# A change to a kernel

A Trainium2 kernel in raw Bass. Each change is traced through the code before it is run; then its result is given, and at the end why.

## The inputs

From the reference program:

~~~python
D_MODEL = 1024
BATCH = 1
SEQ = 256
DEPTH = 2
HG_HEADS = 4
HG_W = D_MODEL // 4
HG_DK = HG_W // HG_HEADS
ML_HEADS = 4
ML_W = D_MODEL // 4
ML_DH = ML_W // ML_HEADS
FX_HEADS = 8
FX_W = D_MODEL // 2
FX_DH = FX_W // FX_HEADS
D_MIX = HG_W + ML_W + FX_W
SPLIT_SIZES = (HG_W, HG_W, HG_W, HG_W, ML_W, ML_W, ML_W, ML_HEADS, ML_HEADS, ML_W, FX_W, FX_W, FX_W, FX_HEADS)
D_IN = 4 * HG_W + 4 * ML_W + 2 * ML_HEADS + 3 * FX_W + FX_HEADS
CONV_K = 4
CHUNK = 64
Q_BLOCK = 128
D_FF = ((8 * D_MODEL // 3 + 127) // 128) * 128
N_EXPERTS = 8
TOP_K = 2
D_FF_EXPERT = 7 * D_MODEL // 2
EXPERT_BLOCK = 256
N_DENSE = (DEPTH + 1) // 2
N_MOE = DEPTH // 2
EPS = 1e-6
kernel_name = "hymba_style_hgrn2_mlstm_fox_moe"
_drawn_inputs = setup_inputs
def setup_inputs(seed: int = 0) -> dict:
    key = jax.random.key(seed)
    ks = jax.random.split(key, 24)
    f32 = jnp.float32
    def nrm(k, shape, scale):
        return jax.random.normal(k, shape, f32) * scale
    return {
        "x": nrm(ks[0], (BATCH, SEQ, D_MODEL), 1.0),
        "attn_norm": 1.0 + nrm(ks[1], (DEPTH, D_MODEL), 0.02),
        "w_in": nrm(ks[2], (DEPTH, D_MODEL, D_IN), D_MODEL ** -0.5),
        "hgrn_lb": nrm(ks[3], (DEPTH, HG_W), 0.5),
        "hgrn_norm": 1.0 + nrm(ks[4], (DEPTH, HG_W), 0.02),
        "mlstm_conv": nrm(ks[5], (DEPTH, CONV_K, 2 * ML_W), CONV_K ** -0.5),
        "mlstm_b_i": nrm(ks[6], (DEPTH, ML_HEADS), 0.1),
        "mlstm_b_f": jnp.linspace(3.0, 6.0, ML_HEADS, dtype=f32)[None, :] + nrm(ks[7], (DEPTH, ML_HEADS), 0.1),
        "mlstm_norm": 1.0 + nrm(ks[8], (DEPTH, ML_W), 0.02),
        "fox_b_f": jnp.linspace(1.0, 6.0, FX_HEADS, dtype=f32)[None, :] + nrm(ks[9], (DEPTH, FX_HEADS), 0.1),
        "w_out": nrm(ks[10], (DEPTH, D_MIX, D_MODEL), D_MIX ** -0.5),
        "ffn_norm": 1.0 + nrm(ks[11], (DEPTH, D_MODEL), 0.02),
        "dense_w_gate": nrm(ks[12], (N_DENSE, D_MODEL, D_FF), D_MODEL ** -0.5),
        "dense_w_up": nrm(ks[13], (N_DENSE, D_MODEL, D_FF), D_MODEL ** -0.5),
        "dense_w_down": nrm(ks[14], (N_DENSE, D_FF, D_MODEL), D_FF ** -0.5),
        "router": nrm(ks[15], (N_MOE, D_MODEL, N_EXPERTS), D_MODEL ** -0.5),
        "moe_w_gate": nrm(ks[16], (N_MOE, N_EXPERTS, D_MODEL, D_FF_EXPERT), D_MODEL ** -0.5),
        "moe_w_up": nrm(ks[17], (N_MOE, N_EXPERTS, D_MODEL, D_FF_EXPERT), D_MODEL ** -0.5),
        "moe_w_down": nrm(ks[18], (N_MOE, N_EXPERTS, D_FF_EXPERT, D_MODEL), D_FF_EXPERT ** -0.5),
        "final_norm": 1.0 + nrm(ks[19], (D_MODEL,), 0.02),
    }
def setup_inputs(seed=0):
    import zlib
    import numpy as np
    out = dict(_drawn_inputs(seed))
    spreads = {}
    factors = {'hgrn_norm': 7.991,
     'mlstm_b_i': 64.0,
     'mlstm_norm': 4.786,
     'final_norm': 22.561,
     'ffn_norm': 2.864}
    for name, (base, spread) in spreads.items():
        noise = np.random.default_rng([zlib.crc32(name.encode()), seed]).standard_normal(out[name].shape)
        drawn = base * np.exp(spread * noise) if base else spread * noise
        out[name] = __import__('jax').numpy.asarray(drawn.astype(out[name].dtype))
    for name, factor in factors.items():
        out[name] = (out[name] * factor).astype(out[name].dtype)
    return out
~~~

## The kernel

This version passes the check below. Parts that the changes do not touch are left out, as marked.

~~~python
from contextlib import ExitStack
import concourse.bass as bass
from concourse import mybir
P = 128
F32 = mybir.dt.float32
F32R = mybir.dt.float32r
I32 = mybir.dt.int32
ALU = mybir.AluOpType
ACT = mybir.ActivationFunctionType
AX = mybir.AxisListType
EPS = 1e-6
BIG = 1e30
BANK = 512
def kernel_body(nc, x, attn_norm, w_in, hgrn_lb, hgrn_norm, mlstm_conv, mlstm_b_i,
                             mlstm_b_f, mlstm_norm, fox_b_f, w_out, ffn_norm, dense_w_gate,
                             dense_w_up, dense_w_down, router, moe_w_gate, moe_w_up, moe_w_down,
                             final_norm, out):
    _, SEQ, D = x.shape
    DEPTH = w_in.shape[0]
    T = SEQ // P
    KD = D // P
    HW = hgrn_norm.shape[1]
    FW = D - 2 * HW
    DH = 64
    NH = HW // DH
    NFH = FW // DH
# ... lines 27 to 31 left out
    assert (T, KD, HW, FW, DEPTH, NE, CK) == (2, 8, 256, 512, 2, 8, 4)
# ... lines 33 to 40 left out
    SLABS = [[(HF0, HW), (HQ0, HW)], [(MQ0, 2 * HW)], [(FQ0, FW)], [(FK0, FW)], [(FV0, FW)],
             [(MV0, HW), (MO0, HW)], [(HI0, 2 * HW)]]
    FEATURE_MAJOR = [True, True, True, True, False, False, False]
    NHALF = 2 * len(SLABS)
    STEPS = NHALF - 2
# ... lines 46 to 50 left out
    ECH = [(c, BANK) for c in range(0, FE, BANK)]
# ... lines 52 to 77 left out
    with ExitStack() as ctx:
        def sb(name, shape, dt=F32):
            return ctx.enter_context(nc.sbuf_tensor(name, shape, dt))
        def sem(name):
            return ctx.enter_context(nc.semaphore(name))
        ps = [ctx.enter_context(nc.psum_tensor(f"bank{i}", [P, BANK], F32)) for i in range(8)]
        X = sb("X", [P, T, D])
# ... lines 85 to 89 left out
        def phase(which, name, shape, dt=F32):
# ... lines 91 to 111 left out
        FZ, TMP, LS, NK = (XNf[:, i * 512:(i + 1) * 512] for i in range(4))
# ... lines 113 to 138 left out
        PICK = sb("PICK", [P, NFH], F32R)
# ... lines 140 to 144 left out
        GB = sb("GB", [P, DEPTH, 16])
        HNG = sb("HNG", [P, DEPTH, 2 * HW])
        WG = sb("WG", [P, DEPTH, KD, 16])
# ... lines 148 to 150 left out
        st = sb("st", [P, 2 * DEPTH + 1, 2, T])
        GA = sb("GA", [P, 4, T, 16])
# ... lines 153 to 160 left out
        PCa = PC[:, 0:16].rearrange("p (l c) -> p l c", l=DEPTH)
        PCf = PC[:, 16:32].rearrange("p (l c) -> p l c", l=DEPTH)
        PCc = PC[:, 32:64].rearrange("p (l j c) -> p l j c", l=DEPTH, j=CK)
        PCl = PC[:, 64:68].rearrange("p (l c) -> p l c", l=DEPTH)
# ... lines 165 to 179 left out
        egain = phase("experts", "egain", [P, D])
        xeh = phase("experts", "xeh", [P, KD, P], F32R)
        xel = phase("experts", "xel", [P, KD, P], F32R)
        sil = phase("experts", "sil", [P, 2, BANK])
        hid = phase("experts", "hid", [P, 2, BANK])
        hdh = phase("experts", "hdh", [P, 2, BANK], F32R)
        hdl = phase("experts", "hdl", [P, 2, BANK], F32R)
        tokens = phase("experts", "tokens", [P, D])
        results = phase("experts", "results", [P, D])
        selS = phase("experts", "selS", [P, T, P])
        places = phase("experts", "places", [P, 2, T])
        placei = phase("experts", "placei", [P, 2, T], I32)
        first_slot = phase("experts", "first_slot", [P, T])
        gathered = raw[:, :, :].rearrange("p r n -> p (r n)")[:, 0:2 * T * D].rearrange("p (c t d) -> p c t d", c=2, t=T)
        fgain = hT[:, 0:4, :].rearrange("p a b -> p (a b)")
        iota = phase("experts", "iota", [P, P])
        cidx = sb("cidx", [P, 2, 16])
        RT = phase("experts", "RT", [P, 12, 16])
        RV = sb("RV", [P, 8, T])
        OH = phase("experts", "OH", [P, 2, 256])
        JB = sb("JB", [P, 5, 16])
        jobs = sb("jobs", [P, 32], I32)
        routed = nc.dram_tensor("routed", [MAXJOBS + 2, P, D], F32, kind="Internal").ap()
        s_x = sem("x_loaded")
        s_rows = sem("gain_rows_loaded")
        s_par = sem("gate_params_loaded")
        s_hg = sem("head_gains_loaded")
        s_rw = sem("router_loaded")
        w_loaded = [sem(f"slot{i}_loaded") for i in range(RING)]
        raw_loaded = [sem(f"raw{i}_loaded") for i in range(RAW)]
        s_fg = sem("final_gain_loaded")
        s_out = sem("out_stored")
        s_cst = sem("consts_ready")
        s_prT = sem("param_rows_turned")
        s_pc = sem("param_cols_ready")
        s_lb = sem("lower_bound_steps")
        s_lba = sem("lower_bound_logs")
        s_ss = sem("square_sums")
        s_rms0 = sem("mean_squares")
        s_rms = sem("inv_rms")
        s_xn = sem("normalised")
        s_xt = sem("normalised_turned")
        s_hT = sem("hT_ready")
        s_res = sem("residual_added")
        s_gp = sem("gates_product")
        s_gv = sem("gate_values")
        s_ga = sem("gate_logs")
# ... lines 227 to 237 left out
        s_pe = sem("projection_evacuated")
        s_h1 = sem("hgrn_gate_logs")
        s_h2 = sem("hgrn_gate_sums")
# ... lines 241 to 336 left out
            return NPC * j + q + 1 + SPLIT
        def half_columns(u, h):
            w = ring[:, slot_of[u] * SLOT:(slot_of[u] + 1) * SLOT].rearrange("p (k n) -> p k n", k=KD)
            return w[:, :, h * SEQ:(h + 1) * SEQ]
        def block_weights(i):
            c, b = i // 4, i % 4
            n = DCH[c][1]
            views = []
            for r in range(3):
                at = slot_of[DENSE0 + 3 * c + r] * SLOT
                w = dring[:, at:at + KD * n]
                if r < 2:
                    views.append(w.rearrange("p (k n) -> p k n", k=KD)[:, :, b * P:(b + 1) * P])
                else:
                    views.append(w[:, b * D:(b + 1) * D])
            return views
        consts = []
        NPAR = 16 * 5 * DEPTH
        RT_CHOSEN = 13
        RT_DIFF = RT_CHOSEN + 1
# ... lines 357 to 373 stand in the diff
            released = {}
            def claim(u, s):
                before = [v for v in range(u) if slot_of[v] == s]
                if before:
                    sp.wait_ge(*released[before[-1]])
                if s >= MIX and u < unit_base[1] and not before:
                    sp.wait_ge(s_pp, NHALF)
                return s
            def columns(u, w, pieces):
                s, at = claim(u, slot_of[u]), 0
                wr = w.rearrange("(k p) n -> p k n", p=P)
                total = sum(n for _, n in pieces)
                for c0, n in pieces:
                    sp.dma_start(slot(u, KD, total)[:, :, at:at + n], wr[:, :, c0:c0 + n])\
                        .then_inc(w_loaded[s], LOADED // len(pieces))
                    at += n
            def rows(u, w, r0, n):
                s = claim(u, slot_of[u])
                sp.dma_start(slot(u, n // P, D), w[r0:r0 + n, :].rearrange("(j p) n -> p j n", p=P))\
                    .then_inc(w_loaded[s], LOADED)
            for l in range(DEPTH):
                u = unit_base[l]
                for i, pieces in enumerate(SLABS):
# ... lines 397 to 402 stand in the diff
                        sp.dma_start(RW[:, :, :], router[0].rearrange("(k p) e -> p k e", p=P)).then_inc(s_rw, 16)
                u += len(SLABS)
                for n in range(2):
                    columns(u + n, w_out[l], [(n * BANK, BANK)])
                    released[u + n] = (s_wo, 4 * l + 2 * n + 2)
                u += 2
                if l == 0:
                    for c0, n in DCH:
                        columns(u, dense_w_gate[0], [(c0, n)])
                        columns(u + 1, dense_w_up[0], [(c0, n)])
                        rows(u + 2, dense_w_down[0], c0, n)
                        if c0 == 0:
                            sp.wait_ge(s_pad, 1)
                        for b in range(c0 // BANK, MAXJOBS + 2, len(DCH)):
                            sp.dma_start(routed[b].rearrange("p (k n) -> p k n", n=P),
                                         MM[:, P:2 * P].unsqueeze(1).to_broadcast([P, KD, P])).then_inc(s_zero, 16)
                        blocks = (c0 + n) // P
                        released[u] = released[u + 1] = (s_gul, blocks)
                        released[u + 2] = (s_dwl, blocks)
                        u += 3
            def job(j, e):
                for q, (kind, c, h) in enumerate(ORDER):
                    c0, n = ECH[c]
                    if q == STORE_AT:
                        sp.wait_ge(s_yh, 2 * j + 2)
                        sp.dma_start(routed[bass.ds(j, 1), :, :].rearrange("o p d -> p (o d)"), results[:, :])\
                            .then_inc(s_st, 16)
                    if q == 20:
                        if isinstance(j, int):
                            sp.wait_ge(s_sent, 16 * 2 * T)
                        sp.wait_ge(s_gx, 2 * j + 2)
                        sp.dma_start(tokens[:, :], routed[bass.ds(j + 2, 1), :, :].rearrange("o p d -> p (o d)"))\
                            .then_inc(s_tok, 16)
                    if isinstance(j, int) and q == 4:
                        sp.wait_ge(s_res, 12)
                        sp.dma_start(egain[:, :], ffn_norm[DEPTH - 1:DEPTH, :].to_broadcast([P, D])).then_inc(s_eg0, 16)
                    if q >= RAW or not isinstance(j, int):
                        sp.wait_ge(s_lo, nth_piece(j, q - RAW))
                    else:
                        if q < 2 * MIX:
                            claim(UNITS, q // 2)
                        else:
                            sp.wait_ge(s_pp, NHALF * DEPTH)
                    if kind == "down":
                        m = n // 2
                        src = moe_w_down[0, bass.ds(e, 1), c0 + h * m:c0 + (h + 1) * m, :]
                        k = m // P
                    else:
                        m = D // 2
                        w = moe_w_gate if kind == "gate" else moe_w_up
                        src = w[0, bass.ds(e, 1), h * m:(h + 1) * m, c0:c0 + n]
                        k = m // P
                    sp.dma_start(raw[:, q % RAW, :].rearrange("p (k n) -> p k n", k=k),
                                 src.rearrange("o (k p) n -> p (o k) n", p=P)).then_inc(raw_loaded[q % RAW], 16)
            job(0, 0)
            sp.wait_ge(s_jl, 1)
            njobs = sp.value_load(jobs[0:1, 16:17], min_val=2, max_val=MAXJOBS)
            with sp.Fori(1, njobs) as j:
                e = sp.value_load(jobs[0:1, bass.ds(j, 1)], min_val=0, max_val=NE - 1)
                job(j, e)
            sp.wait_ge(s_yh, 2 * njobs + 2)
            sp.dma_start(routed[bass.ds(njobs, 1), :, :].rearrange("o p d -> p (o d)"), results[:, :])\
                .then_inc(s_last, 16)
            sp.wait_ge(s_lg, 1)
            sp.dma_start(fgain, final_norm.rearrange("(a d) -> a d", a=1).to_broadcast([P, D])).then_inc(s_fg, 16)
            for t in range(T):
                sp.wait_ge(s_fin, t + 1)
                sp.dma_start(out[0, t * P:(t + 1) * P, :], XN[:, t, :]).then_inc(s_out, 16)
            sp.wait_ge(s_out, 16 * T)
        @block.gpsimd
        def _(pool):
# ... lines 474 to 482 left out
            def inv_rms(i):
                pool.wait_ge(s_ss, 2 * i + 2)
                pool.tensor_scalar(st[:, i, 1, :], st[:, i, 0, :], 1.0 / D, EPS, ALU.mult, ALU.add).then_inc(s_rms0, 1)
# ... lines 486 to 494 left out
            done(pool.memset(G2f[:, 2 * P:2 * P + NFH], 0.0))
            select(G2f[:, 2 * P:2 * P + NFH], ALU.not_equal, [[-1, NFH]], 0, 1, 1.0)
            select(G2f[:, 2 * P:2 * P + NFH], ALU.not_equal, [[-1, NFH]], -32, 1, 1.0)
            pool.wait_ge(s_cst, n[0])
            done(pool.tensor_copy(NM[:, :], G2f[:, 0:2 * P]))
            done(pool.tensor_copy(PICK[:, :], G2f[:, 2 * P:2 * P + NFH]))
# ... lines 501 to 523 left out
            for l in range(DEPTH):
# ... lines 525 to 533 left out
                for k in range(1, LEVELS):
# ... lines 535 to 538 left out
                    elif l:
# ... lines 540 to 542 left out
                pool.tensor_scalar(G2[:, :, NH:, :], G2[:, :, NH:, :], 0.5, 0.5, ALU.mult, ALU.add).then_inc(s_g2, 1)
                pool.wait_ge(s_g2, 2 * l + 1)
                pool.wait_ge(s_hg, 16 * 2 * DEPTH)
                g2 = G2[:, :, :, :].rearrange("p t h d -> p t (h d)")
                pool.tensor_tensor(g2, g2, HNG[:, l, :].unsqueeze(1).to_broadcast([P, T, 2 * HW]), ALU.mult).then_inc(s_g2, 1)
                for t in range(T):
                    pool.wait_ge(s_hs, T * l + t + 1)
                    pool.tensor_scalar(hs[:, 1, t, :], hs[:, 0, t, :], 1.0 / DH, EPS, ALU.mult, ALU.add).then_inc(s_hr0, 1)
# ... lines 551 to 554 left out
            pool.iota(iota[:, :], [[1, P]], base=0, channel_multiplier=0,
                      allow_small_or_imprecise_dtypes=True).then_inc(s_iota, 1)
            for t in range(T):
                pool.wait_ge(s_xt, 4 * (2 * DEPTH - 1) + 2 * t + 2)
                pool.tensor_tensor(XN[:, t, :], XN[:, t, :], egain[:, :], ALU.mult).then_inc(s_xg, 1)
            pool.wait_ge(s_zero, 16 * (MAXJOBS + 2))
            pool.wait_ge(s_place, 1)
            pool.wait_ge(s_xg, T)
            for c in range(2):
                for t in range(T):
                    pool.indirect_dma_start(routed.rearrange("b p d -> (b p) d"),
                                            bass.IndirectOffsetOnAxis(ap=placei[:, c, t:t + 1], axis=0),
                                            XN[:, t, :], None).then_inc(s_sent, 16)
            pool.wait_ge(s_last, 16)
            for t in range(T):
                for c in range(2):
                    pool.indirect_dma_start(gathered[:, c, t, :], None, routed.rearrange("b p d -> (b p) d"),
                                            bass.IndirectOffsetOnAxis(ap=placei[:, c, t:t + 1], axis=0))\
                        .then_inc(s_back[t], 16)
            inv_rms(2 * DEPTH)
        NCONST = consts[0]
# ... lines 576 to 586 stand in the diff
            def evacuate(l, i):
                act.wait_ge(s_pp, NHALF * l + i + 1)
                b = ps[i % 2]
                two = b[:, :].rearrange("p (c t) -> p c t", c=2)
                t = i % 2
                if i == 0:
                    act.copy(FZ, b[:, :]).then_inc(s_pe, 1)
                elif i == 1:
                    act.copy(HQ[:, :], b[:, :]).then_inc(s_pe, 1)
                elif i in (2, 3):
                    act.wait_ge(s_pad, l + 1)
                    act.copy(MR[:, 2 * t:2 * t + 2, CK - 1:], two).then_inc(s_pe, 1)
                elif i in (4, 5):
                    act.mul(FQ[:, 2 * t:2 * t + 2, :], two, SCALE).then_inc(s_pe, 1)
                elif i in (6, 7):
                    act.copy(FK[:, 2 * t:2 * t + 2, :], two).then_inc(s_pe, 1)
                elif i in (8, 9):
                    act.copy(FV[:, :, 256 * t:256 * t + 256], two).then_inc(s_pe, 1)
                else:
                    dst = (VM[:, :, :, 0:DH], G2[:, :, NH:, :],
                           HV[:, :, :].rearrange("p t (h d) -> p t h d", h=NH), G2[:, :, 0:NH, :])[i - 10]
                    act.copy(dst, b[:, :].rearrange("p (t h d) -> p t h d", t=T, h=NH)).then_inc(s_pe, 1)
                if i + 2 < NHALF:
                    weights_high(l, i + 2)
            def weights_high(l, i):
                u = unit_base[l] + i // 2
                act.wait_ge(w_loaded[slot_of[u]], LOADED * turn_of[u])
                act.copy(winh[:, i % 2, :, :], half_columns(u, i % 2)).then_inc(s_wih, 1)
            def turned_high(l, dst, n):
                for b in range(4):
                    t, c = b // 2, 4 * (b % 2)
                    act.wait_ge(s_hT, n + b + 1)
                    act.copy(dst[:, c:c + 4, t * P:(t + 1) * P], hT[:, c:c + 4, t * P:(t + 1) * P]).then_inc(s_hTh, 1)
            def log1p_exp_neg_abs(dst, src, s, v, bias=None):
                if bias is None:
                    act.activation(dst, src, ACT.Abs).then_inc(s, 1)
                else:
                    for c in range(2):
                        ins = act.activation(dst[:, 256 * c:256 * c + 256], src[:, 256 * c:256 * c + 256], ACT.Abs,
                                             bias=bias[:, c:c + 1])
                    ins.then_inc(s, 1)
                act.wait_ge(s, v + 1)
                act.activation(dst, dst, ACT.Exp, scale=-1.0).then_inc(s, 1)
                act.wait_ge(s, v + 2)
                act.activation(dst, dst, ACT.Ln, bias=1.0).then_inc(s, 1)
# ... lines 632 to 637 left out
                    for c in range(n):
                        ins = act.activation(PP[g % 2][:, (p * n + c) * w:(p * n + c + 1) * w], ps[4 + p][:, c * w:(c + 1) * w],
                                             ACT.Exp, bias=nmx[:, g, p * n + c:p * n + c + 1],
                                             accum_out=rs[:, g, 0, p * n + c:p * n + c + 1])
                ins.then_inc(s_ex, 1)
            def attn_turned(l, g, p):
                act.wait_ge(s_tp, 6 * l + 2 * g + p + 1)
                if g:
                    act.wait_ge(s_pv, 3 * l + g)
                act.copy(PT[:, p * 512:p * 512 + 512], ps[6][:, :]).then_inc(s_te, 1)
            def attn_out(l, g):
                act.wait_ge(s_pv, 3 * l + g + 1)
                if g == 0:
                    act.copy(mixT[:, 4:8, 0:P], ps[7][:, :].rearrange("p (c t) -> p c t", c=4)).then_inc(s_fo, 1)
                else:
                    act.copy(mixT[:, 2 + 2 * g:4 + 2 * g, P:SEQ],
                             ps[7][:, 0:256].rearrange("p (c t) -> p c t", c=2)).then_inc(s_fo, 1)
            for l in range(DEPTH):
                act.preload_act_table_set("natural_log_exp_and_others")
                square_sums(2 * l)
# ... lines 658 to 675 stand in the diff
                    act.activation(HK[:, :], NK, ACT.Exp, scale=-1.0).then_inc(s_hk, 1)
                else:
                    for c in range(2):
                        ins = act.activation(HK[:, 256 * c:256 * c + 256], NK[:, 256 * c:256 * c + 256], ACT.Exp,
                                             scale=-1.0, bias=LB[:, 3, c:c + 1])
                    ins.then_inc(s_hk, 1)
                    log1p_exp_neg_abs(TMP, LS, s_h1, h1 + 3, bias=LB[:, 4, :])
                for k in range(STEPS):
                    if 1 <= k < LEVELS:
                        act.wait_ge(s_d0, (LEVELS - 1) * l + k)
                        act.activation(DX[:, k % 2, :], DX[:, k % 2, :], ACT.Abs).then_inc(s_dxa, 1)
                        act.wait_ge(s_dxa, (LEVELS - 1) * l + k)
                        act.activation(DX[:, k % 2, :], DX[:, k % 2, :], ACT.Exp, scale=-1.0).then_inc(s_dx, 1)
                    if k >= 8 and k - 8 < 3:
                        attn_exp(l, k - 8)
                    if 9 <= k:
                        attn_turned(l, k - 9, 1)
                    evacuate(l, k + 2)
                    if k == 4:
                        act.wait_ge(s_m, l + 1)
                        act.activation(em[:, :, :], bb[:, :, :], ACT.Exp, scale=-1.0).then_inc(s_em, 1)
                    if k == 6:
                        act.wait_ge(s_cc, l + 1)
                        act.wait_ge(s_ctz, l + 1)
                        act.copy(CT[0:NFH, :], ps[7][0:NFH, 0:SEQ]).then_inc(s_cth, 1)
# ... lines 701 to 709 left out
                act.wait_ge(s_pe, NHALF * (l + 1))
# ... lines 711 to 800 left out
            square_sums(2 * DEPTH)
        @block.vector
        def _(dve):
            def bc(ap, shape):
                return ap.to_broadcast(shape)
            def normalise(i):
                dve.wait_ge(s_rms, i + 1)
                for t in range(T):
                    dve.tensor_scalar(XN[:, t, :], X[:, t, :], st[:, i, 1, t:t + 1], None, ALU.mult).then_inc(s_xn, 1)
            def turned(i, gain):
                for b in range(4):
                    t, c = b // 2, 4 * (b % 2)
                    dve.wait_ge(s_xt, 4 * i + b + 1)
                    dve.tensor_tensor(hT[:, c:c + 4, t * P:(t + 1) * P], ps[b][:, :].rearrange("p (c t) -> p c t", c=4),
                                      bc(gain[:, c:c + 4].unsqueeze(2), [P, 4, P]), ALU.mult).then_inc(s_hT, 1)
            def turned_low(high_, low_, n):
                for b in range(4):
# ... lines 818 to 820 left out
                    dve.tensor_tensor(low_[v], hT[v], high_[v].bitcast(F32), ALU.subtract).then_inc(s_hTl, 1)
            def gate_up_low(i):
                for r, w in enumerate(block_weights(i)[0:2]):
                    dve.wait_ge(s_guh, 2 * i + r + 1)
                    ins = dve.tensor_tensor(gul[:, i % 2, r, :, :], w, guh[:, i % 2, r, :, :].bitcast(F32), ALU.subtract)
                ins.then_inc(s_gul, 1)
            def weights_low(l, i):
                dve.wait_ge(s_wih, NHALF * l + i + 1)
                dve.tensor_tensor(winl[:, i % 2, :, :], half_columns(unit_base[l] + i // 2, i % 2),
                                  winh[:, i % 2, :, :].bitcast(F32), ALU.subtract).then_inc(s_wil, 1)
            def add_residual(ready):
                for n in range(2):
                    for t in range(T):
                        ready(n, t)
                        xs = X[:, t, n * BANK:(n + 1) * BANK]
                        dve.tensor_tensor(xs, xs, ps[4 + 2 * n + t][:, :], ALU.add).then_inc(s_res, 1)
            def level_difference(l, k):
                if k >= 3:
                    dve.wait_ge(s_kd, (LEVELS - 1) * l + k - 2)
                elif l:
                    dve.wait_ge(s_kd, (LEVELS - 1) * l)
                d = DX[:, k % 2, :]
                if k < 8:
                    v, h = halves(B[:, :], k), 2 ** (k - 1)
                    dve.tensor_tensor(halves(d, k), v, bc(v[:, :, h - 1:h], [P, 512 // (2 * h), 2 * h]), ALU.subtract)\
                        .then_inc(s_d0, 1)
                else:
                    v = B[:, :].rearrange("p (c t s) -> p c t s", c=2, t=T)
                    w = d.rearrange("p (c t s) -> p c t s", c=2, t=T)
                    dve.tensor_tensor(w[:, :, 0, :], v[:, :, 0, :], bc(v[:, :, 0, P - 1:P], [P, 2, P]), ALU.subtract)
# ... lines 851 to 867 left out
            def attn_max(l, g):
                n, w = (4, P) if g == 0 else (2, SEQ)
                dve.wait_ge(s_S, 3 * l + g + 1)
                for p in range(2):
                    ins = dve.tensor_reduce(nmx[:, g, p * n:(p + 1) * n], ps[4 + p][:, :].rearrange("p (c s) -> p c s", c=n),
                                            AX.X, ALU.max)
# ... lines 874 to 883 left out
            def convolve(l, j):
                dve.wait_ge(s_pe, NHALF * l + 4)
# ... lines 886 to 888 left out
                for c in range(4):
# ... lines 890 to 892 left out
                    else:
                        ins = dve.scalar_tensor_tensor(out=MC[:, c, :], in0=MR[:, c, j:j + SEQ], scalar=w,
                                                       in1=MC[:, c, :], op0=ALU.mult, op1=ALU.add)
                    ins.then_inc(s_cv, 1)
            def lower_bound():
                dve.wait_ge(s_lba, 3)
                dve.wait_ge(s_lb, 1)
                dve.scalar_tensor_tensor(out=LB[:, 2, :], in0=LB[:, 0, :], scalar=0.0, in1=LB[:, 1, :],
                                         op0=ALU.min, op1=ALU.subtract).then_inc(s_lb, 1)
                dve.scalar_tensor_tensor(out=LBT[:, 0, :], in0=LB[:, 0, :], scalar=0.0, in1=LB[:, 1, :],
                                         op0=ALU.max, op1=ALU.add).then_inc(s_lb, 1)
                dve.wait_ge(s_lb, 3)
                dve.tensor_scalar(LB[:, 3, :], LBT[:, 0, :], -1.0, None, ALU.mult).then_inc(s_lb, 1)
                dve.wait_ge(s_lb, 4)
                dve.tensor_tensor(LB[:, 4, :], LB[:, 3, :], LB[:, 2, :], ALU.subtract).then_inc(s_lb, 1)
            dve.wait_ge(s_prT, 1)
            dve.tensor_copy(PC[:, :], ps[6][:, 0:68]).then_inc(s_pc, 1)
            dve.wait_ge(s_pc, 1)
            dve.tensor_tensor(LB[:, 0, :], PCl[:, 1, :], PCl[:, 0, :], ALU.subtract).then_inc(s_lb, 1)
            for l in range(DEPTH):
                normalise(2 * l)
                if l:
                    weights_low(l, 0)
                turned(2 * l, PCa[:, l, :])
                turned_low(hTh, hTl, 8 * l)
                if not l:
                    weights_low(l, 0)
# ... lines 920 to 925 stand in the diff
                                  bc(GB[:, l, :].unsqueeze(1), [P, T, 16]), ALU.add).then_inc(s_gv, 1)
                dve.wait_ge(s_gv, l + 1)
                dve.wait_ge(s_ga, 3 * l + 3)
                dve.scalar_tensor_tensor(out=GA[:, 1, :, :], in0=GA[:, 0, :, :], scalar=0.0, in1=GA[:, 3, :, :],
# ... lines 930 to 941 stand in the diff
                dve.tensor_copy(bb[:, :, :], cb).then_inc(s_a, 1)
                lf = LS
                if l:
                    dve.wait_ge(s_h2, h2 + 2)
                    dve.wait_ge(s_lb, 5)
                    for c in range(2):
                        dve.tensor_scalar(FZ[:, 256 * c:256 * c + 256], LS[:, 256 * c:256 * c + 256], LB[:, 3, c:c + 1],
                                          LB[:, 2, c:c + 1], ALU.add, ALU.max).then_inc(s_h2, 1)
                    weights_low(l, 3)
                    dve.wait_ge(s_h2, h2 + 4)
                    dve.wait_ge(s_h1, 9)
                    dve.tensor_tensor(LF[:, :], FZ, TMP, ALU.add).then_inc(s_h2, 1)
                    lf = LF[:, :]
                    dve.wait_ge(s_h2, h2 + 5)
                else:
                    dve.wait_ge(s_h2, 2)
                dve.wait_ge(s_cst, NCONST)
                for c in range(4):
                    v = slice(c * P, (c + 1) * P)
                    dve.tensor_tensor_scan(B[:, v], lf[:, v], MM[:, P:2 * P], 0.0, ALU.add, ALU.add).then_inc(s_b, 1)
                dve.wait_ge(s_b, 4 * l + 4)
                if not l:
                    weights_low(l, 3)
                level_difference(l, 1)
                for k in range(STEPS):
# ... lines 967 to 978 left out
                    if k == 4:
                        dve.wait_ge(s_gi, l + 1)
                        dve.wait_ge(s_a, 2 * l + 2)
                        dve.tensor_tensor(bb[:, :, :], bb[:, :, :], ps[7][:, 400:408].rearrange("p (t h) -> p t h", t=T),
                                          ALU.add).then_inc(s_m, 1)
                    if k == 6:
                        dve.wait_ge(s_gb, l + 1)
                        dve.wait_ge(s_cv, 4 * CK * (l + 1))
                        for h in range(NH):
                            g = ps[4 + h // 2][:, (h % 2) * SEQ:(h % 2 + 1) * SEQ]
                            dve.scalar_tensor_tensor(out=E[:, h // 2, h % 2, 0:SEQ], in0=g, scalar=aa[:, 0, h:h + 1],
                                                     in1=MM[:, :], op0=ALU.add, op1=ALU.min).then_inc(s_e0, 1)
                            dve.scalar_tensor_tensor(out=E[:, h // 2, h % 2, SEQ:], in0=g[:, P:], scalar=aa[:, 1, h:h + 1],
                                                     in1=MM[:, 0:P], op0=ALU.add, op1=ALU.min).then_inc(s_e0, 1)
                    if k == 7:
                        dve.wait_ge(s_cth, l + 1)
                        dve.tensor_tensor(CT[32:32 + NFH, :], ps[7][0:NFH, 0:SEQ], CT[0:NFH, :].bitcast(F32),
                                          ALU.subtract).then_inc(s_ctl, 1)
# ... lines 997 to 1006 left out
                    if k + 4 < NHALF:
                        weights_low(l, k + 4)
# ... lines 1009 to 1024 left out
                for t in range(T):
                    dve.wait_ge(s_sq, T * l + t + 1)
                    dve.tensor_reduce(hs[:, 0, t, :], SQ[:, t, :, :], AX.X, ALU.add).then_inc(s_hs, 1)
# ... lines 1028 to 1042 left out
                if l == 0:
                    turned_low(dTh, dTl, 4)
                    gate_up_low(1)
                    for i in range(NB):
                        dve.wait_ge(s_dwh, i + 1)
                        dve.tensor_tensor(dwl[:, i % 2, :], block_weights(i)[2], dwh[:, i % 2, :].bitcast(F32),
                                          ALU.subtract).then_inc(s_dwl, 1)
# ... lines 1050 to 1052 left out
                        dve.tensor_tensor(HTl[:, i % 2, :], HT[i % 4], HTh[:, i % 2, :].bitcast(F32), ALU.subtract)\
# ... lines 1054 to 1057 left out
            def piece_low(j, q):
                dve.wait_ge(s_hi, nth_piece(j, q))
                dve.tensor_tensor(low[:, q % SPLIT, :], raw[:, q % RAW, :], high[:, q % SPLIT, :].bitcast(F32),
                                  ALU.subtract).then_inc(s_lo, 1)
# ... lines 1062 to 1074 left out
            def top(src, eq, cs, first, v):
                then(dve.tensor_reduce(v, row(src), AX.X, ALU.max))
                then(dve.tensor_tensor(row(eq), row(src), bc(v.unsqueeze(2), [P, T, NE]), ALU.is_equal))
                for t in range(T):
                    then(dve.tensor_tensor_scan(row(cs)[:, t, :], row(eq)[:, t, :], MM[:, P:P + NE], 0.0, ALU.add, ALU.add))
# ... lines 1080 to 1084 left out
            then(dve.scalar_tensor_tensor(out=RT[:, 4, :], in0=RT[:, 3, :], scalar=-BIG, in1=RT[:, 0, :],
                                          op0=ALU.mult, op1=ALU.add))
            top(4, 5, 6, 7, RV[:, 1, :])
            then(dve.tensor_tensor(RT[:, 10, :], RT[:, 3, :], RT[:, 7, :], ALU.add))
            assert step[0] == RT_CHOSEN
            then(dve.tensor_tensor(RV[:, 2, :], RV[:, 1, :], RV[:, 0, :], ALU.subtract))
# ... lines 1091 to 1095 left out
            then(dve.tensor_scalar(first_slot[:, :], first_slot[:, :], -1.0, None, ALU.add))
# ... lines 1097 to 1101 left out
            then(dve.tensor_tensor_scan(JB[:, 1, :], JB[:, 0, :], MM[:, P:P + 16], 0.0, ALU.add, ALU.add))
# ... lines 1103 to 1106 left out
            def by_job(dst, src):
                then(dve.tensor_tensor(oh[1], oh[0], bc(src.unsqueeze(1), full), ALU.mult))
                then(dve.tensor_reduce(dst, oh[1], AX.X, ALU.add))
# ... lines 1110 to 1112 left out
            dve.tensor_scalar(jobs[:, 17:18], JB[:, 1, 15:16], -1.0, None, ALU.add).then_inc(s_jl, 1)
            dve.wait_ge(s_rx, 1)
            then(dve.tensor_scalar(RV[:, 4, :], RV[:, 3, :], 1.0, None, ALU.add))
# ... lines 1116 to 1118 left out
            then(dve.tensor_scalar(JB[:, 3, 0:NE], starts, float(P), -1.0, ALU.mult, ALU.add))
            then(dve.tensor_tensor(row(8), rank, bc(JB[:, 3, 0:NE].unsqueeze(1), [P, T, NE]), ALU.add))
            for c, chosen in enumerate((3, 7)):
                then(dve.tensor_tensor(row(9), row(8), row(chosen), ALU.mult))
                then(dve.tensor_reduce(places[:, c, :], row(9), AX.X, ALU.add))
            dve.tensor_copy(placei[:, :, :], places[:, :, :]).then_inc(s_place, 1)
            def tokens_low(j, banks=(0, 1)):
                for b in banks:
                    dve.wait_ge(s_xh, 2 * j + b + 1)
                    dve.tensor_tensor(xel[:, 4 * b:4 * b + 4, :], ps[2 + b][:, :].rearrange("p (c s) -> p c s", c=4),
                                      xeh[:, 4 * b:4 * b + 4, :].bitcast(F32), ALU.subtract).then_inc(s_xl, 1)
            def add_results(t):
                dve.wait_ge(s_back[t], 32)
                for c in range(2):
                    for n in range(2):
                        if c:
                            dve.wait_ge(s_ca, 4 * t + n + 1)
                        xs, v = X[:, t, n * BANK:(n + 1) * BANK], slice(n * BANK, (n + 1) * BANK)
                        dve.scalar_tensor_tensor(out=xs, in0=gathered[:, c, t, v], scalar=RV[:, 5 + c, t:t + 1], in1=xs,
                                                 op0=ALU.mult, op1=ALU.add).then_inc(s_ca, 1)
            def hidden_low(j, c):
                dve.wait_ge(s_hh, NCH * j + c + 1)
                dve.tensor_tensor(hdl[:, c % 2, :], ps[6][:, :], hdh[:, c % 2, :].bitcast(F32), ALU.subtract).then_inc(s_hl, 1)
# ... lines 1142 to 1171 left out
            dve.wait_ge(s_rms, 2 * DEPTH + 1)
            dve.wait_ge(s_fg, 16)
            for t in range(T):
                dve.scalar_tensor_tensor(out=XN[:, t, :], in0=X[:, t, :], scalar=st[:, 2 * DEPTH, 1, t:t + 1], in1=fgain,
                                         op0=ALU.mult, op1=ALU.mult).then_inc(s_fin, 1)
        @block.tensor
        def _(pe):
# ... lines 1179 to 1182 left out
            def turn(i):
                for b in range(4):
                    t, c0 = b // 2, 4 * (b % 2)
                    pe.wait_ge(s_xn, 2 * i + t + 1)
                    for c in range(4):
                        ins = pe.transpose(ps[b][:, c * P:(c + 1) * P], XN[:, t, (c0 + c) * P:(c0 + c + 1) * P], ident[:, :])
# ... lines 1189 to 1192 left out
            def project(l, i, between=None):
                s = i // 2
                pe.wait_ge(s_hTl, 8 * l + 4)
                pe.wait_ge(s_wil, NHALF * l + i + 1)
                if i >= 2:
                    pe.wait_ge(s_pe, NHALF * l + i - 1)
                b, wh, wl = ps[i % 2], winh[:, i % 2, :, :], winl[:, i % 2, :, :]
                for f in range(2):
                    o, v = b[:, f * SEQ:(f + 1) * SEQ], slice(f * P, (f + 1) * P)
                    for k in range(KD):
                        if FEATURE_MAJOR[s]:
                            ins = three(o, wh[:, k, v], wl[:, k, v], hTh[:, k, :], hTl[:, k, :], k == 0, k == KD - 1)
                        else:
                            ins = three(o, hTh[:, k, v], hTl[:, k, v], wh[:, k, :], wl[:, k, :], k == 0, k == KD - 1)
                    if f == 0 and between is not None:
                        between()
                ins.then_inc(s_pp, 1)
# ... lines 1210 to 1232 left out
            def attn_scores(l, g):
                if g == 0:
                    pe.wait_ge(s_e0, 8 * (l + 1))
                    pe.wait_ge(s_pe, NHALF * l + 8)
# ... lines 1237 to 1239 left out
                heads = range(NFH) if g == 0 else range(4 * (g - 1), 4 * g)
                n, w, qt = (4, P, 0) if g == 0 else (2, SEQ, 1)
                for p in range(2):
                    pe.matmul(ps[4 + p][:, :].rearrange("q (c s) -> q c s", c=n), identr[:, :],
                              NM[:, 2 * P - w:].unsqueeze(1).to_broadcast([P, n, w]), start=True, stop=False,
                              skip_group_check=True)
                for h in heads:
                    at = (h // 2 * w) % BANK
                    pe.matmul(ps[4 + h % 2][:, at:at + w], PICK[:, h:h + 1].to_broadcast([P, P]), CT[:, 0:w],
# ... lines 1249 to 1261 left out
                    v = (4 * p + b) * P
                    ins = pe.transpose(ps[6][:, b * P:(b + 1) * P], PP[g % 2][:, v:v + P], ident[:, :])
                ins.then_inc(s_tp, 1)
            def attn_apply(l, g):
                pe.wait_ge(s_te, 6 * l + 2 * g + 2)
                pe.wait_ge(s_pe, NHALF * l + 10)
                pe.wait_ge(s_em, l + 1)
                if g:
                    pe.wait_ge(s_fo, 3 * l + g)
                heads = range(NFH) if g == 0 else range(4 * (g - 1), 4 * g)
                for h in heads:
                    p, c = h % 2, h // 2 if g == 0 else (h // 2) % 2
                    o = ps[7][DH * p:DH * p + DH, c * P:(c + 1) * P]
                    tiles = 1 if g == 0 else T
                    for t in range(tiles):
                        b = 4 * p + (c if g == 0 else 2 * c + t)
                        ins = pe.matmul(o, FV[:, t, h * DH:(h + 1) * DH], PT[:, b * P:(b + 1) * P],
                                        start=(t == 0), stop=(t == tiles - 1))
                ins.then_inc(s_pv, 1)
            pe.wait_ge(s_cst, 2)
            pe.wait_ge(s_rows, 16 * 4)
# ... lines 1283 to 1296 stand in the diff
                pe.matmul(ps[7][:, 32:36], UO[:, 0:P], GA[:, 1, 0, NH:2 * NH], start=True, stop=True)
                pe.matmul(ps[7][:, 36:40], UO[:, P:2 * P], GA[:, 1, 0, NH:2 * NH], start=True, stop=False)
                pe.matmul(ps[7][:, 36:40], UO[:, 0:P], GA[:, 1, 1, NH:2 * NH], start=False, stop=True).then_inc(s_cb, 1)
                for k in range(STEPS):
                    if k == 1:
                        pe.wait_ge(s_a, 2 * l + 2)
                        for t in range(T):
                            ins = pe.transpose(ps[7][0:NH, 64 + t * P:64 + (t + 1) * P], aa[:, t, :], ident[:, :])
                        ins.then_inc(s_aT, 1)
                    project(l, k + 2, (lambda: attn_turn(l, k - 9, 1)) if k >= 9 else None)
                    if k == 3:
                        pe.wait_ge(s_g, T * (l + 1))
                        for t in range(T):
                            ins = pe.transpose(ps[7][:, 400 + t * NH:400 + (t + 1) * NH], gT[:, t * P:(t + 1) * P], ident[0:NH, 0:NH])
                        ins.then_inc(s_gi, 1)
                        for h in range(NH):
                            ins = pe.matmul(ps[4 + h // 2][:, (h % 2) * SEQ:(h % 2 + 1) * SEQ], SEL[:, h, :], gT[:, :],
                                            start=True, stop=True)
                        ins.then_inc(s_gb, 1)
                    if k == 5:
                        pe.wait_ge(s_ls, 2 * l + 2)
                        pe.wait_ge(s_m, l + 1)
                        pe.matmul(ps[7][0:NFH, 0:P], GA[:, 2, 0, 2 * NH:], UO[:, 0:P], start=True, stop=True)
                        pe.matmul(ps[7][0:NFH, P:SEQ], GA[:, 2, 0, 2 * NH:], UO[:, P:], start=True, stop=False)
                        pe.matmul(ps[7][0:NFH, P:SEQ], GA[:, 2, 1, 2 * NH:], UO[:, 0:P], start=False, stop=True).then_inc(s_cc, 1)
# ... lines 1322 to 1343 left out
                pe.wait_ge(s_pe, NHALF * (l + 1))
# ... lines 1345 to 1382 left out
                if l == DEPTH - 1:
# ... lines 1384 to 1412 left out
            for t in range(T):
                pe.wait_ge(s_hT, 4 * (2 * DEPTH - 1) + 2 * t + 2)
# ... lines 1415 to 1445 left out
            with pe.Fori(0, njobs) as j:
# ... lines 1447 to 1453 left out
                for q, (kind, c, h) in enumerate(ORDER):
# ... lines 1455 to 1457 left out
                    if (kind, h) == ("gate", 0):
                        if c == 0:
                            pe.wait_ge(s_xl, 2 * j + 1)
                        elif c >= 2:
# ... lines 1462 to 1487 left out
_INS = ['x', 'attn_norm', 'w_in', 'hgrn_lb', 'hgrn_norm', 'mlstm_conv', 'mlstm_b_i', 'mlstm_b_f', 'mlstm_norm',
        'fox_b_f', 'w_out', 'ffn_norm', 'dense_w_gate', 'dense_w_up', 'dense_w_down', 'router', 'moe_w_gate',
# ... lines 1490 to 1506 left out
~~~

## The check

Each version is built for the chip and then run in the instruction-level simulator with its race detector on. The run must end, and the outputs must be finite and agree with the reference within bounds. A version can fail by a data race, a semaphore race, a deadlock, NaN or inf, wrong values, a read of memory that it has not written, or a refusal by the build. The simulator fills memory that was never written with NaN and refuses most reads of bytes that still belong to an earlier tile. The race detector takes semaphore waits and drains, with what follows from them, as order. Queue order serves between TensorE's matmuls and transposes, except in the row-tile case below; on another engine it does not order a compute instruction's write after an earlier compute instruction's read, whatever the distance. It also counts as data races, when nothing orders them, two engines on one PSUM bank and 32-partition quadrant, reads included; two matmuls from different row tiles of one tiling mode into one bank and quadrant; and two Pool instructions in which different Q7 cores both read or both write the same 16 partitions, the cores being counted from each operand's start partition. A wait on an engine's compute instruction covers its earlier compute instructions. Most reads of SBUF or PSUM bytes last written under another tensor's name are refused, padding included.

## Change 1, to the kernel above

~~~diff
--- before.py
+++ after.py
@@ -357,17 +357,18 @@
         block = ctx.enter_context(nc.Block())
         @block.sync
         def _(sp):
-            sp.dma_start(X[:, :, :], x[0].rearrange("(t p) d -> p t d", p=P)).then_inc(s_x, 16)
+            for t in range(T):
+                sp.dma_start(X[:, t, :], x[0, t * P:(t + 1) * P, :]).then_inc(s_x, 16)
             sp.dma_start(PR[0:16, :], attn_norm.rearrange("l (c p) -> (l c) p", p=P)).then_inc(s_rows, 16)
             sp.dma_start(PR[16:32, :], ffn_norm.rearrange("l (c p) -> (l c) p", p=P)).then_inc(s_rows, 16)
             sp.dma_start(PR[32:64, :], mlstm_conv.rearrange("l j (c p) -> (l j c) p", p=P)).then_inc(s_rows, 16)
             sp.dma_start(PR[64:68, :], hgrn_lb.rearrange("l (c p) -> (l c) p", p=P)).then_inc(s_rows, 16)
-            for l in range(DEPTH):
-                for src, c0, n in ((mlstm_b_i, 0, NH), (mlstm_b_f, NH, NH), (fox_b_f, 2 * NH, NFH)):
-                    sp.dma_start(GB[:, l, c0:c0 + n], src[l:l + 1, :].to_broadcast([P, n])).then_inc(s_par, 16)
+            def gate_params(l):
                 wi = w_in[l].rearrange("(k p) n -> p k n", p=P)
                 sp.dma_start(WG[:, l, :, 0:2 * NH], wi[:, :, MI0:MI0 + 2 * NH]).then_inc(s_par, 16)
                 sp.dma_start(WG[:, l, :, 2 * NH:16], wi[:, :, FF0:FF0 + NFH]).then_inc(s_par, 16)
+                for src, c0, n in ((mlstm_b_i, 0, NH), (mlstm_b_f, NH, NH), (fox_b_f, 2 * NH, NFH)):
+                    sp.dma_start(GB[:, l, c0:c0 + n], src[l:l + 1, :].to_broadcast([P, n])).then_inc(s_par, 16)
             def slot(u, k, n):
                 r = dring if DENSE0 <= u < unit_base[1] else ring
                 return r[:, slot_of[u] * SLOT:slot_of[u] * SLOT + k * n].rearrange("p (k n) -> p k n", k=k)
@@ -397,6 +398,9 @@
                     columns(u + i, w_in[l], pieces)
                     released[u + i] = (s_wil, NHALF * l + 2 * i + 2)
                     if l == 0 and i == 0:
+                        gate_params(0)
+                    if l == 0 and i == 1:
+                        gate_params(1)
                         for ll in range(DEPTH):
                             sp.dma_start(HNG[:, ll, 0:HW], hgrn_norm[ll:ll + 1, :].to_broadcast([P, HW])).then_inc(s_hg, 16)
                             sp.dma_start(HNG[:, ll, HW:], mlstm_norm[ll:ll + 1, :].to_broadcast([P, HW])).then_inc(s_hg, 16)
@@ -576,11 +580,11 @@
         @block.scalar
         def _(act):
             def square_sums(i):
-                if i == 0:
-                    act.wait_ge(s_x, 16)
-                elif i < 2 * DEPTH:
+                if 0 < i < 2 * DEPTH:
                     act.wait_ge(s_res, 4 * i)
                 for t in range(T):
+                    if i == 0:
+                        act.wait_ge(s_x, 16 * (t + 1))
                     if i == 2 * DEPTH:
                         act.wait_ge(s_ca, 4 * t + 4)
                     act.activation(XN[:, t, :], X[:, t, :], ACT.Square, accum_out=st[:, i, 0, t:t + 1]).then_inc(s_ss, 1)
@@ -658,18 +662,15 @@
                 if l == 0:
                     act.wait_ge(s_lb, 1)
                     log1p_exp_neg_abs(LB[:, 1, :], LB[:, 0, :], s_lba, 0)
-                if l:
-                    weights_high(l, 0)
+                weights_high(l, 0)
                 turned_high(l, hTh, 8 * l)
-                if not l:
-                    weights_high(l, 0)
                 weights_high(l, 1)
-                act.wait_ge(s_gv, l + 1)
-                log1p_exp_neg_abs(GA[:, 3, :, :], GA[:, 0, :, :], s_ga, 3 * l)
                 evacuate(l, 0)
                 act.wait_ge(s_pe, NHALF * l + 1)
                 h1 = 3 * l
                 log1p_exp_neg_abs(TMP, FZ, s_h1, h1)
+                act.wait_ge(s_gv, l + 1)
+                log1p_exp_neg_abs(GA[:, 3, :, :], GA[:, 0, :, :], s_ga, 3 * l)
                 evacuate(l, 1)
                 act.wait_ge(s_h2, (2, 4)[l])
                 if l == 0:
@@ -920,6 +921,12 @@
                 if l == 0:
                     lower_bound()
                 weights_low(l, 1)
+                weights_low(l, 2)
+                dve.wait_ge(s_h1, 3 * l + 3)
+                dve.wait_ge(s_pe, NHALF * l + 1)
+                h2 = 2 * l
+                dve.scalar_tensor_tensor(out=LS, in0=FZ, scalar=0.0, in1=TMP, op0=ALU.min, op1=ALU.subtract).then_inc(s_h2, 1)
+                dve.scalar_tensor_tensor(out=NK, in0=FZ, scalar=0.0, in1=TMP, op0=ALU.max, op1=ALU.add).then_inc(s_h2, 1)
                 dve.wait_ge(s_par, NPAR)
                 dve.wait_ge(s_gp, l + 1)
                 dve.tensor_tensor(GA[:, 0, :, :], ps[7][:, 0:32].rearrange("p (t g) -> p t g", t=T),
@@ -930,12 +937,6 @@
                                          op0=ALU.min, op1=ALU.subtract).then_inc(s_ls, 1)
                 dve.wait_ge(s_ls, 2 * l + 1)
                 dve.tensor_scalar(GA[:, 2, :, :], GA[:, 1, :, :], -1.0, None, ALU.mult).then_inc(s_ls, 1)
-                weights_low(l, 2)
-                dve.wait_ge(s_h1, 3 * l + 3)
-                dve.wait_ge(s_pe, NHALF * l + 1)
-                h2 = 2 * l
-                dve.scalar_tensor_tensor(out=LS, in0=FZ, scalar=0.0, in1=TMP, op0=ALU.min, op1=ALU.subtract).then_inc(s_h2, 1)
-                dve.scalar_tensor_tensor(out=NK, in0=FZ, scalar=0.0, in1=TMP, op0=ALU.max, op1=ALU.add).then_inc(s_h2, 1)
                 dve.wait_ge(s_cb, l + 1)
                 cb = ps[7][:, 32:40].rearrange("p (t h) -> p t h", t=T)
                 dve.tensor_tensor(aa[:, :, :], GA[:, 0, :, 0:NH], cb, ALU.subtract).then_inc(s_a, 1)
@@ -1283,14 +1284,13 @@
             pe.transpose(ps[6][:, 0:68], PR[:, :], ident[0:68, 0:68]).then_inc(s_prT, 1)
             for l in range(DEPTH):
                 turn(2 * l)
+                project(l, 0)
                 pe.wait_ge(s_par, NPAR)
-                pe.wait_ge(s_hT, 4 * (2 * l) + 4)
                 for t in range(T):
                     for k in range(KD):
                         ins = pe.matmul(ps[7][:, t * 16:(t + 1) * 16], hT[:, k, t * P:(t + 1) * P], WG[:, l, k, :],
                                         start=(k == 0), stop=(k == KD - 1))
                 ins.then_inc(s_gp, 1)
-                project(l, 0)
                 project(l, 1)
                 pe.wait_ge(s_cst, NCONST)
                 pe.wait_ge(s_ls, 2 * l + 1)
~~~

### Trace

1. The hunks, in the diff's order:
 - sync start: the one X load becomes T=2 loads, `X[:, t, :]`, both with `.then_inc(s_x, 16)`. The GB and WG loads move into `gate_params(l)` on `s_par`.
 - sync slab loop: `gate_params(0)` after slab 0, `gate_params(1)` and the HNG loads after slab 1 (`w_loaded`, `s_par`, `s_hg`).
 - scalar `square_sums`: `wait_ge(s_x, 16)` becomes `wait_ge(s_x, 16 * (t + 1))` inside the t loop.
 - scalar layer start: `weights_high(l, 0)` always precedes `turned_high`. The log on GA[:, 3] moves after the log on TMP (`s_gv`, `s_ga`, `s_h1`).
 - vector: `weights_low(l, 2)` and the LS and NK operations move ahead of the `s_par`/`s_gp` waits.
 - tensor: `project(l, 0)` moves ahead of the gate matmuls into ps[7], and the `s_hT` wait goes.

2. The X loads. Shapes: `X[:, t, :]` is [128, 1024] and `x[0, t*128:(t+1)*128, :]` is [128, 1024]. Together the two loads cover the same bytes as before. Legal and complete.

3. The order of the X loads. SP issues load 0 (+16 on `s_x`), then load 1 (+16 on `s_x`), with no wait between them. Both have 128 partitions as the slowest dimension, so both run on up to 16 DMA engines, which finish independently.

4. The consumer. At i=0, t=0 the scalar queue executes `act.wait_ge(s_x, 16)`, then `Square` on `X[:, 0, :]`. At t=1 it waits for 32, the total of both loads, which is unambiguous. Question: does 16 mean that load 0 has landed? The Trainium skill's DMA page says that a DMA's 16 arrives as one increment per engine, and that when two DMAs in flight share a semaphore, a wait for the first's count can pass on the second's early completions. It asks for one semaphore per in-flight slot. Ten increments from load 0 plus six from load 1 already make 16.

5. Could anything else order load 1 after the t=0 wait? Between the two `dma_start` calls in `for t in range(T)` there is no wait. The same page says completion is not FIFO per issuing engine, so sharing the SP queue does not help. The scalar engine has no other X wait ahead of that Square at l=0: `preload_act_table_set` precedes `square_sums(0)` and carries no count. So the wait at 16 can be met by increments of either DMA. The old code had one DMA on `s_x`, where 16 was its full count. The fault stands.

6. Do the other partial counts touched have the same form? `s_par`: each layer makes 2 WG and 3 GB loads, so 5*2 = 10 loads, and NPAR = 16*5*2 = 160 is the total; both `wait_ge(s_par, NPAR)` are full. `s_hg`: 4 loads, waited at 16*2*2 = 64, full. `s_rows`: 4 loads, waited at 64. All sound.

7. Sync order: does delaying `s_par` block anything? PE needs `s_par` only after `project(0, 0)`, which needs slab 0. `gate_params(1)` follows the issue of slab 1. A claim for slab 0 or 1 could wait through `s >= MIX`, on `s_pp` at 14. Slab 1 must be loaded before `project(0, 2)`, as `weights_high(0, 2)` waits on it, so such a wait would have stopped the old code as well. `slot_of` is left out, but the new placement adds no dependency there. HNG is first needed by Pool at the `g2` multiply, long after slab 1. Closed.

8. Scalar order, l=0. `weights_high(0, 0)` waits only on `w_loaded` and writes winh half 0. `turned_high` waits for `s_hT`, produced by `turned(0, ...)` on the vector queue, which comes before `turned_low` and `weights_low(0, 0)`. No cycle. At l=1 the relative order is as before.

9. Forward chain for the log move, l=0. PE `project(0, 0)` waits `s_hTl` 4 and `s_wil` 1, both ahead on the vector queue, and gives `s_pp` 1. Scalar `evacuate(0, 0)` copies ps[0] to FZ (`s_pe` 1), then `weights_high(0, 2)` gives `s_wih` 3. The TMP log gives `s_h1` 1 to 3. Vector `weights_low(0, 2)` waits `s_wih` 3, then `s_h1` 3 and `s_pe` 1, and writes LS and NK (`s_h2` 2). It then waits `s_par` and `s_gp` 1, which PE gives after `project(0, 0)`. `s_gv` 1 frees the scalar GA log, `s_ga` 3 frees the vector, and `evacuate(0, 1)` waits `s_pp` 2 from `project(0, 1)`, which needs `s_wil` 2 from `weights_low(0, 1)`. No cycle. Layer 1 repeats it with `s_h2` from 2 to 4, `s_h1` 6 (3 more follow to 9), `s_pp` 15.

10. winl and winh reuse. `weights_high(l, 2)` rewrites winh half 0 only after `evacuate(l, 0)` waited for `s_pp` of project 0. `weights_low(l, 2)` writes winl half 0 after `s_wih`, so after that same product. Closed by `act.wait_ge(s_pp, NHALF * l + i + 1)`.

11. The removed `s_hT` wait: do the gate matmuls read hT too early? `project(l, 0)` waits `s_hTl` 8l+4. Its subtracts follow `s_hTh`, whose copies each waited `s_hT`, so all four blocks are complete. ps[0] is also free: `turned` reads it before the same `s_hTl` count.

12. FZ, TMP, LS and NK are views of XN. FZ is written after `s_pp`; by PE's order turn(2l) precedes project(l, 0), so the XN reads have ended. LS and NK follow `s_pe` and `s_h1`, hence the same point. ps[7] keeps the same writer sequence apart from project(l, 0), which uses ps[0]. No new conflict.

13. Weighing. The reordering of gate parameters, logs and products closes. The one fault is the shared `s_x`: `act.wait_ge(s_x, 16)` can be satisfied by a mix of two unordered DMAs' increments, which holds on every build because no order exists between them. It is also an unprotected read of `X[:, 0, :]`, but the ambiguous wait comes first, at the first scalar instruction that depends on a load. The forecast is a semaphore race on `s_x`.

Verdict before the run: it fails with a semaphore race (chance of passing: 6 in 100).

### Result

The version failed with a semaphore race.

~~~text
SemaphoreRace: Activation (I-882) waits for semaphore $100 x_loaded >= 16, which can be met by SP (I-102) (incremented it to 16) and also by SP (I-103) (incremented it to 32): on hardware the wait may pass after either.
~~~

## Why change 1 failed

Another version passed the same check. Against the failing version:

~~~diff
--- before.py
+++ after.py
@@ -200,7 +200,7 @@
         JB = sb("JB", [P, 5, 16])
         jobs = sb("jobs", [P, 32], I32)
         routed = nc.dram_tensor("routed", [MAXJOBS + 2, P, D], F32, kind="Internal").ap()
-        s_x = sem("x_loaded")
+        s_x = [sem(f"x_loaded{t}") for t in range(T)]
         s_rows = sem("gain_rows_loaded")
         s_par = sem("gate_params_loaded")
         s_hg = sem("head_gains_loaded")
@@ -358,7 +358,7 @@
         @block.sync
         def _(sp):
             for t in range(T):
-                sp.dma_start(X[:, t, :], x[0, t * P:(t + 1) * P, :]).then_inc(s_x, 16)
+                sp.dma_start(X[:, t, :], x[0, t * P:(t + 1) * P, :]).then_inc(s_x[t], 16)
             sp.dma_start(PR[0:16, :], attn_norm.rearrange("l (c p) -> (l c) p", p=P)).then_inc(s_rows, 16)
             sp.dma_start(PR[16:32, :], ffn_norm.rearrange("l (c p) -> (l c) p", p=P)).then_inc(s_rows, 16)
             sp.dma_start(PR[32:64, :], mlstm_conv.rearrange("l j (c p) -> (l j c) p", p=P)).then_inc(s_rows, 16)
@@ -584,7 +584,7 @@
                     act.wait_ge(s_res, 4 * i)
                 for t in range(T):
                     if i == 0:
-                        act.wait_ge(s_x, 16 * (t + 1))
+                        act.wait_ge(s_x[t], 16)
                     if i == 2 * DEPTH:
                         act.wait_ge(s_ca, 4 * t + 4)
                     act.activation(XN[:, t, :], X[:, t, :], ACT.Square, accum_out=st[:, i, 0, t:t + 1]).then_inc(s_ss, 1)
~~~

Change 1 splits the one X load into two: `sp.dma_start(X[:, t, :], x[0, t * P:(t + 1) * P, :]).then_inc(s_x, 16)` for t=0 and t=1. SP issues both with no wait between them. In `square_sums(0)` the scalar engine then runs `act.wait_ge(s_x, 16 * (t + 1))`, which at t=0 is a wait for 16. The message matches: Activation (I-882) waits for 16, SP (I-102) takes `x_loaded` to 16, SP (I-103) to 32, and the wait may pass after either. The later wait for 32 needs both loads and is unambiguous.

The kernel before the change had the same wait for 16, but a single load of all of X raised `s_x`, so 16 was its full count.

The rule is in the message and on the Trainium skill's DMA page: each engine adds its own increment, so two DMAs in flight on one semaphore can fill a count together before the first has landed. The page asks for one semaphore per in-flight slot.

The repair gives each load its own `s_x[t]` and waits `act.wait_ge(s_x[t], 16)`. Sixteen is then the full count of exactly the load whose rows are squared: a cure. A chip can be harmed too, because `Square` could read part of `X[:, 0, :]` stale; the page reports such stale reads on trn2. This kernel on a chip: not run.

The trace in hindsight. The forecast was right. Steps 3 to 5 decided it: two unordered loads, one semaphore, and a first wait at 16, which the message confirms with counts of 16 and 32. The recounted totals hold: 160 for `s_par`, 64 for `s_hg` and 64 for `s_rows`. Step 7 rested on the left-out `slot_of`, and step 11 took the wait of `turned_low` on `s_hTh` from left-out lines. The passing version keeps the reordered projections, gate loads and logs, so the simulator's pass settles the doubts about deadlock and order in steps 7 to 12 for the check, though not for a chip. The unprotected read in step 13 is the same fault, and it is absent from the passing version.

To carry over. When one DMA is split into several with stepped waits on its old semaphore, check whether any wait below the total can be filled by another piece still in flight; if one can, give each piece its own semaphore, wait only for the total, or order the other piece after the wait or after the pieces that the wait counts.
